# A change to a kernel

A Trainium2 kernel in raw Bass. Each change is traced through the code before it is run; then its result is given, and at the end why.

## The inputs

From the reference program:

~~~python
D_MODEL = 1024
BATCH = 1
SEQ = 256
DEPTH = 1
PLE_DIM = 256
HEAD_DIM = 64
FOX_HEADS = 8
RWKV_HEADS = 8
FOX_WIDTH = FOX_HEADS * HEAD_DIM
RWKV_WIDTH = RWKV_HEADS * HEAD_DIM
MIX_WIDTH = FOX_WIDTH + RWKV_WIDTH
Q_BLOCK = 128
DECAY_LORA = 64
ICLR_LORA = 64
GATE_LORA = 128
FOX_IN = 4 * FOX_WIDTH + FOX_HEADS
RWKV_IN = 3 * RWKV_WIDTH + DECAY_LORA + ICLR_LORA + GATE_LORA
IN_WIDTH = FOX_IN + RWKV_IN
FOX_SPLIT_IDX = (FOX_WIDTH, 2 * FOX_WIDTH, 3 * FOX_WIDTH, 4 * FOX_WIDTH)
RWKV_SPLIT_IDX = (RWKV_WIDTH, 2 * RWKV_WIDTH, 3 * RWKV_WIDTH,
                  3 * RWKV_WIDTH + DECAY_LORA, 3 * RWKV_WIDTH + DECAY_LORA + ICLR_LORA)
N_EXPERTS = 32
TOP_K = 4
EXPERT_FF = 1024
SWIGLU_LIMIT = 7.0
SWIGLU_ALPHA = 1.702
MOE_BLOCK = 256
NORM_EPS = 1e-6
GN_EPS = 64e-5
kernel_name = "fox_rwkv7_hybrid_moe_ple_block"
~~~

The reference program's inputs, by name, type and shape:

~~~text
x: float32 [1, 256, 1024]
p: float32 [1, 1, 256, 256]
mix_norm: float32 [1, 1024]
w_in: float32 [1, 1024, 3848]
fox_f_bias: float32 [1, 8]
fox_q_norm: float32 [1, 64]
fox_k_norm: float32 [1, 64]
rwkv_mu: float32 [1, 1792]
rwkv_w0: float32 [1, 512]
rwkv_w2: float32 [1, 64, 512]
rwkv_a0: float32 [1, 512]
rwkv_a2: float32 [1, 64, 512]
rwkv_g2: float32 [1, 128, 512]
rwkv_k_k: float32 [1, 512]
rwkv_k_a: float32 [1, 512]
rwkv_r_k: float32 [1, 8, 64]
rwkv_ln_w: float32 [1, 512]
rwkv_ln_b: float32 [1, 512]
w_out: float32 [1, 1024, 1024]
moe_norm: float32 [1, 1024]
w_router: float32 [1, 1024, 32]
b_router: float32 [1, 32]
w_gu: float32 [1, 32, 1024, 2048]
b_gu: float32 [1, 32, 2048]
w_down: float32 [1, 32, 1024, 1024]
b_down: float32 [1, 32, 1024]
ple_norm: float32 [1, 1024]
w_ple_gate: float32 [1, 1024, 1024]
w_ple_proj: float32 [1, 256, 1024]
final_norm: float32 [1024]
~~~

## The kernel

This version passes the check below. Parts that the changes do not touch are left out, as marked.

~~~python
from contextlib import ExitStack
import concourse.bass as bass
from concourse import mybir
F32 = mybir.dt.float32
F16 = mybir.dt.float16
I32 = mybir.dt.int32
ALU = mybir.AluOpType
ACT = mybir.ActivationFunctionType
AX = mybir.AxisListType
P = 128
D = 1024
SEQ = 256
TB = SEQ // P
KD = D // P
# ... lines 15 to 33 left out
NSLOT = 6
PW = 512
# ... lines 36 to 42 left out
Z_PIECE = [0] * 2 + [1] * 4 + [2] * 4 + [3] * 4 + [4] * 4 + [5] * 4 + [6] * 4
NZ = len(Z_PIECE)
# ... lines 45 to 99 left out
    elif kind == "u":
        mixv += [f"u{n}"]
    elif kind == "d":
        mixv += [f"s{n}"]
    elif kind in ("x", "y"):
        mixa += [f"{kind}{n}"]
DVE_STEPS = (["init", "hn0", "hn1"] + [f"hT{k}" for k in range(0, KD, 2)]
             + [f"sh{n}" for n in range(6)] + ["ksq", "scan"] + [f"sh{n}" for n in range(6, 10)] + ["kmax", "kk", "bprod"]
             + [f"sh{n}" for n in range(10, 14)] + ["tildes"]
             + mixv + ["wr", "cent", "vsq", "mix", "xo00", "xo01", "half0", "T00", "xo10", "half1", "T01", "xo11",
                       "sel0", "sel1", "rt", "top", "gr", "rr", "rrT", "valid", "oh", "tabs"])
ACT_STEPS = (["ssq0", "rstd0", "ssq1", "rstd1"] + [f"hT{k}" for k in range(1, KD, 2)]
             + [f"z{n}" for n in range(6)] + ["lz", "z6", "swaa"] + [f"z{n}" for n in range(7, 10)] + ["nk", "exps", "g"]
             + [f"z{n}" for n in range(10, 18)] + mixa
             + ["gsd", "sq00", "sq01", "rx0", "sq10", "T10", "sq11", "T11", "rx1", "lex", "pp0", "pp2", "grT"])
def fox_rwkv7_moe_ple(nc, t, out):
    with ExitStack() as ctx:
        def sb(name, shape, dt=F32):
            return ctx.enter_context(nc.sbuf_tensor(name, shape, dt))
        def sem(name):
            return ctx.enter_context(nc.semaphore(name))
        PS = ctx.enter_context(nc.psum_tensor("PS", [P, 8, 512], F32))
        PSF = PS[:, :, :].rearrange("p b n -> p (b n)")
        ring = sb("ring", [P, NSLOT, KD * PW])
        con = sb("con", [P, NCONST])
        prm = sb("prm", [P, NPARAM])
        xq = sb("xq", [P, TB * D])
        hT = sb("hT", [P, KD, SEQ])
        B = sb("B", [P, 15, D])
        FG = sb("FG", [P, NJ, SEQ])
        FV = sb("FV", [P, TB, FOXW])
        rz = sb("rz", [P, 4, SEQ + 4])
        LZ = sb("LZ", [P, 2, SEQ])
        lora = sb("lora", [P, 2 * FOXW])
        wff = sb("wff", [P, KD, NHEAD])
        wr = sb("wr", [P, KD, NE])
        brt = sb("brt", [P, NE])
        S = sb("S", [P, 2, NJ * HD])
        XU = sb("XU", [P, 2, NJ * HD])
        WC = sb("WC", [P, NJ * NC])
        col = sb("col", [P, 32])
        epsc = sb("epsc", [P, 4])
        EI = sb("EI", [1, 64], I32)
        RI = sb("RI", [P, IW, TB])
        GI = sb("GI", [P, IW, TB])
        bT = FG[:, :, :].rearrange("p a b -> p (a b)")[0:2 * NE, :]
        def c_(name):
            return con[:, CONST[name][0]:CONST[name][1]]
        def p_(name, i=0):
            a = PARAM[name][0] + i
            return prm[:, a:a + 1]
        ident = prm[:, PARAM["ident"][0]:PARAM["ident"][1]]
        def flat(i):
            return B[:, PLACE[i], :]
        def b4(i):
            return flat(i).rearrange("p (j t) -> p j t", j=NJ)
        def b16(i):
            return flat(i).rearrange("p (g c) -> p g c", g=NJ * NC)
        def bank(b, w=512):
            return PS[:, b, 0:w]
        def banks16(b):
            return PSF[:, b * 512:b * 512 + 1024].rearrange("p (g c) -> p g c", g=16)
        def two(b):
            return PSF[:, b * 512:b * 512 + 1024]
        xs = xq[:, :].rearrange("p (b d) -> p b d", b=TB)
        QT = xq[:, 0:D].rearrange("p (j t) -> p j t", j=NJ)
        KT = xq[:, D:2 * D].rearrange("p (j t) -> p j t", j=NJ)
        scale_x = [B[:, PLACE[b], 0:P] for b in range(TB)]
        AR = B[:, PLACE[10]:PLACE[10] + 2, :].rearrange("p a n -> p (a n)").rearrange("p (g s c) -> p g s c", g=16, s=2)
        rzf = rz[:, :, :].rearrange("p a b -> p (a b)")[:, 0:1024]
        att = [a[:, 0:768].rearrange("p (h n) -> p h n", h=2) for a in (rzf, lora)]
        attT = flat(1)[:, 0:768]
# ... lines 172 to 177 stand in the diff
        gate, junk = ring[:, 0, 0:2 * D], ring[:, 1, :]
        wproj0 = hT[:, :, :].rearrange("p a b -> p (a b)")[:, 0:2 * PW].rearrange("p (k n) -> p k n", k=2)
        wproj1 = LZ[:, :, :].rearrange("p a b -> p (a b)"), lora[:, 0:PW]
        pTt = XU[:, :, :].rearrange("p a n -> p (a n)").rearrange("p (k t) -> p k t", k=2)
        ht2 = hT[:, :, :].rearrange("p a b -> p (a b)")
        bdn = con[:, CONST["blk"][0]:CONST["blk"][0] + D]
        e_g, e_s, e_l, e_act = (ht2[:, 512 * a:512 * a + 512] for a in range(4))
        fv2 = FV[:, :, :].rearrange("p a b -> p (a b)")
        tmp8 = fv2[0:8, 0:768].rearrange("p (s t) -> p s t", s=3)
        def z_bank(n):
            return 2 if n == NZ + 2 else n % 4
        xT, aT = fv2[:, 0:512], fv2[:, 512:1024]
        PM = rzf[:, 0:TB * SLOTS].rearrange("p (b t) -> p b t", b=TB)
        PG = rzf[:, 128:128 + 2 * TB * SLOTS].rearrange("p (b t) -> p b t", b=TB)
        GTs = rzf[:, 512:768]
        OHB = rzf[0:2 * NE, 768:768 + SLOTS]
        ysb = B[:, 14, 0:512]
        Xg = B[:, 14, 512:1024]
        LG = S[:, 1, 0:72].rearrange("p (b e) -> p b e", b=TB)
        LGR = S[:, 1, 72:144].rearrange("p (b e) -> p b e", b=TB)
        TOP = S[:, 1, 144:160].rearrange("p (b n) -> p b n", b=TB)
        CK = LZ[:, :, :].rearrange("p a b -> p (a b)")[:, 0:3 * P]
        SCORES = (6, 0, 6, 0)
        STATE_X, STATE_U, STATE_D, STATE_Y = (4 * 512 + SEQ * n for n in (0, 1, 0, 2))
        R = S[:, 0, :].rearrange("p (s e) -> p s e", e=NE)
        RR = aT.rearrange("p (s e) -> p s e", e=NE)
        RRT, GRT = lora[:, 0:SEQ], lora[:, SEQ:2 * SEQ]
        SEL4 = lora[:, 2 * SEQ:3 * SEQ].rearrange("p (b n) -> p b n", b=TB)
        OH = lora[:, 768:768 + IW]
        EF = lora[:, 848:848 + IW]
        s_x = [sem(f"x{b}_landed") for b in range(TB)]
        s_prm = sem("parameters_landed")
        s_in = sem("constants_landed")
        s_aux = sem("small_weights_landed")
        s_slot = [sem(f"slot{i}_landed") for i in range(NSLOT)]
# ... lines 213 to 220 stand in the diff
        s_gf = sem("final_gain_landed")
        s_pe = sem("tensor_steps_done")
        s_dve = sem("vector_steps_done")
        s_act = sem("scalar_steps_done")
        s_vl = sem("vector_op_done")
        s_al = sem("scalar_op_done")
        s_used = sem("expert_pieces_used")
        s_sel = sem("selection_built")
        s_ohb = sem("expert_one_hot_built")
        s_gath = sem("tokens_gathered")
        s_xg = sem("gathered_tokens_in_sbuf")
        s_xtp = sem("gathered_tokens_transposed")
        s_xT = sem("transposed_tokens_in_sbuf")
        s_gtp = sem("gate_matrix_transposed")
        s_gt = sem("gate_matrix_in_sbuf")
        s_glu = sem("glu_clamped")
        s_sig = sem("glu_sigmoid_done")
        s_eact = sem("expert_activation_done")
        s_atp = sem("activation_transposed")
        s_aT = sem("transposed_activation_in_sbuf")
        s_ysb = sem("expert_output_in_sbuf")
        s_scat = sem("expert_output_added")
        s_tpe = sem("tail_tensor_steps_done")
        s_tdve = sem("tail_vector_steps_done")
        s_tact = sem("tail_scalar_steps_done")
        s_out = sem("output_stored")
        def value(names):
            return {n: i + 1 for i, n in enumerate(names)}
        pe_at = value(PE_STEPS)
        dve_at, act_at = value(DVE_STEPS), value(ACT_STEPS)
        TPE_STEPS = ["s0", "s1", "pl1", "t00", "t01", "t10", "gate0", "t11", "gate1", "gate2", "gate3", "gate4"]
        TDVE_STEPS = ["x300", "x301", "hT00", "x310", "x311", "hT10", "half0", "half1",
                      "gp0", "x40", "gp1", "x41", "part0", "gp2", "x42", "gain01", "gp3", "x43", "gain10", "sum1", "part1",
                      "gp4", "x44", "sq4", "out11", "out00"]
        TACT_STEPS = ["hT01", "sq00", "sq01", "ln0", "rstd0", "hT11", "sq10", "sq11", "ln1", "rstd1", "gate0", "sq0",
                      "gate1", "sq1", "gate2", "sq2", "gate3", "sq3", "gate4", "lnA", "lnB", "rstdB", "out10", "out01"]
        tpe_at, tdve_at, tact_at = value(TPE_STEPS), value(TDVE_STEPS), value(TACT_STEPS)
        tables = {"dve": (DVE_STEPS, s_dve), "act": (ACT_STEPS, s_act), "pe": (PE_STEPS, s_pe),
                  "tdve": (TDVE_STEPS, s_tdve), "tact": (TACT_STEPS, s_tact), "tpe": (TPE_STEPS, s_tpe)}
        done = dict.fromkeys(tables, 0)
        def finish(ins, who, name):
            names, s = tables[who]
            assert names[done[who]] == name, (who, names[done[who]], name)
            done[who] += 1
            ins.then_inc(s, 1)
        block = ctx.enter_context(nc.Block())
        @block.sync
        def _(sp):
            sp.dma_start(xs[:, 0, :], t["x"][:, 0:D]).then_inc(s_x[0], 16)
            sp.dma_start(prm[:, :], t["prm"]).then_inc(s_prm, 16)
            sp.dma_start(xs[:, 1, :], t["x"][:, D:2 * D]).then_inc(s_x[1], 16)
            def piece(n, src, cols):
                sp.dma_start(ring[:, n % NSLOT, 0:KD * cols], src).then_inc(s_slot[n % NSLOT], 16)
            for n in range(NSLOT):
                piece(n, t[f"wz{n}"], ZP[n][1])
                if n == 1:
                    sp.dma_start(con[:, :], t["con"]).then_inc(s_in, 16)
                    sp.dma_start(lora[:, :], t["lora"]).then_inc(s_aux, 16)
                    sp.dma_start(wff[:, :, :], t["wff"].rearrange("p (k n) -> p k n", k=KD)).then_inc(s_aux, 16)
# ... lines 280 to 286 stand in the diff
            piece(6, t["wz6"], PW)
            after(5)
            piece(7, t["wz7"], PW)
            after(9)
            first_item(2)
            after(13)
            first_item(3)
            after(17)
            sp.dma_start(ring[:, 4, :], t["wo"][0]).then_inc(s_slot[4], 16)
            after(21)
            sp.dma_start(ring[:, 5, :], t["wo"][1]).then_inc(s_slot[5], 16)
            after(23)
            first_item(0)
            after(NZ + 2)
            first_item(1)
# ... lines 302 to 328 stand in the diff
            sp.wait_ge(s_dve, dve_at["tabs"])
            pairs = sp.value_load(EI[0:1, NITEM + 2:NITEM + 3], min_val=NE // 2 - 2, max_val=NITEM // 2 - 2)
            last_pair = pairs + 1
# ... lines 332 to 358 stand in the diff
            sp.wait_ge(s_used, 12 * last_pair + 6)
            sp.dma_start(gfin, t["gfin"]).then_inc(s_gf, 16)
            def store(b, q):
                sp.dma_start(out[:, b, q * PW:(q + 1) * PW], xs[:, b, q * PW:(q + 1) * PW]).then_inc(s_out, 16)
            sp.wait_ge(s_tact, tact_at["out10"])
            store(1, 0)
            sp.wait_ge(s_tdve, tdve_at["out11"])
            store(1, 1)
            sp.wait_ge(s_tact, tact_at["out01"])
            store(0, 1)
            sp.wait_ge(s_tdve, tdve_at["out00"])
            store(0, 0)
            sp.wait_ge(s_out, 16 * 4)
        @block.tensor
        def _(pe):
            def fin(mm, name):
                finish(mm, "pe", name)
            blk = c_("blk")
            pe.wait_ge(s_prm, 16)
            for b in range(TB):
                pe.wait_ge(s_x[b], 16)
                pe.wait_ge(s_dve, dve_at[f"hn{b}"])
                for k in range(KD):
                    mm = pe.matmul(PS[:, k, b * P:(b + 1) * P], xs[:, b, k * P:(k + 1) * P], scale_x[b], start=True, stop=True)
                    if b == TB - 1:
                        fin(mm, f"hT{k}")
            pe.wait_ge(s_act, act_at[f"hT{KD - 1}"])
            pe.wait_ge(s_dve, dve_at[f"hT{KD - 2}"])
            def z(n, halves=(0, 1)):
                if n >= 4 and 0 in halves:
                    pe.wait_ge(s_act, act_at[f"z{n - 4}"])
                    if n in (NZ - 2, NZ - 1):
                        pe.wait_ge(s_act, act_at["qln"])
                    elif n == NZ - 3:
                        pe.wait_ge(s_act, act_at["kln"])
                    elif n > NZ:
                        pe.wait_ge(s_act, act_at["kln"])
                        pe.wait_ge(s_act, act_at[f"z{NZ - 3}"])
                piece = Z_PIECE[n] if n < NZ else 7
                first = n >= NZ or n == 0 or Z_PIECE[n - 1] != piece
                if first and n != NZ:
                    pe.wait_ge(s_slot[piece % NSLOT], 16 * (piece // NSLOT + 1))
                if n == NZ:
                    pe.wait_ge(s_aux, 64)
                width = ZP[piece][1]
                w = ring[:, piece % NSLOT, 0:KD * width].rearrange("p (k c) -> p k c", k=KD)
                at = (n - Z_PIECE.index(piece)) * P if n < NZ else 0
                for k in range(4 * halves[0], 4 * halves[-1] + 4):
                    flags = dict(start=(k == 0), stop=(k == KD - 1))
                    if n < NZ:
                        mm = pe.matmul(bank(z_bank(n), SEQ), w[:, k, at:at + P], hT[:, k, :], **flags)
                    elif n == NZ:
                        mm = pe.matmul(PS[0:NHEAD, z_bank(n), 0:SEQ], wff[:, k, :], hT[:, k, :], **flags)
                    else:
                        b = n - NZ - 1
                        mm = pe.matmul(bank(z_bank(n)), hT[:, k, b * P:(b + 1) * P], w[:, k, :], **flags)
                if 1 in halves:
                    fin(mm, f"z{n}")
            def sums(b0, src, name):
                for j in range(NJ):
                    mm = pe.matmul(PS[:, b0 + j // 2, (j % 2) * SEQ:(j % 2 + 1) * SEQ], blk, src[:, j, :],
                                   start=True, stop=True)
                fin(mm, name)
            for n in range(7):
                z(n)
            pe.wait_ge(s_act, act_at["lz"])
            pe.wait_ge(s_aux, 64)
            for j in range(NJ):
                cols = slice((j % 2) * SEQ, (j % 2 + 1) * SEQ)
                pe.matmul(PS[:, 4 + j // 2, cols], lora[0:64, j * P:(j + 1) * P], LZ[0:64, 0, :], start=True, stop=True)
                mm = pe.matmul(PS[:, 6 + j // 2, cols], lora[64:P, j * P:(j + 1) * P], LZ[64:P, 0, :],
                               start=True, stop=True)
            fin(mm, "uwua")
# ... lines 432 to 441 left out
            def half(h2):
                return slice(64 * h2, 64 * h2 + 64)
            def per_head(*products, n=CH):
                for g in range(16):
                    for b0, lhs, rhs, turned in products:
                        for h2 in range(2):
                            f = PSF[half(h2 ^ turned), b0 * 512 + g * n:b0 * 512 + (g + 1) * n]
                            mm = pe.matmul(f, lhs(half(h2), g), rhs(half(h2), g), start=True, stop=True)
# ... lines 450 to 511 left out
            def heads(kind, j):
                both = [(2 * j + h2, slice(64 * h2, 64 * h2 + 64)) for h2 in range(2)]
                if kind == "sc":
# ... lines 515 to 521 left out
                    for h2, (h, rows) in enumerate(both):
                        r = slice(rows.start, rows.start + 8)
# ... lines 524 to 550 left out
            def state(kind, c):
                def both(at, pairs):
                    for j in range(NJ):
                        g = j * NC + c
                        for i, (lhs, rhs) in enumerate(pairs):
                            for h2 in range(2):
                                rows = half(h2)
                                mm = pe.matmul(PSF[rows, at + j * 64:at + (j + 1) * 64], lhs(rows, g, j), rhs(rows, g, j),
# ... lines 559 to 597 left out
            def w_out(b, q, ks):
                w = ring[:, 4 + q, :].rearrange("p (k c) -> p k c", k=KD)
# ... lines 600 to 645 left out
            def project_late(b):
                for k in range(2):
                    mm = pe.matmul(bank(6 + b), pTt[:, k, b * P:(b + 1) * P], wproj1[k], start=(k == 0), stop=(k == 1))
                if b == 1:
                    finish(mm, "tpe", "pl1")
            pe.wait_ge(s_dve, dve_at["sel0"])
            pe.matmul(PS[:, 4, 0:NE], c_("tri"), R[:, 2, :], start=True, stop=True)
            pe.matmul(PS[:, 4, NE:2 * NE], c_("ones")[:, 0:P], R[:, 2, :], start=True, stop=False)
            pe.wait_ge(s_ple, 32)
            project(0, 0)
            project(0, 1)
            pe.wait_ge(s_dve, dve_at["sel1"])
            fin(pe.matmul(PS[:, 4, NE:2 * NE], c_("tri"), R[:, 3, :], start=False, stop=True), "rank")
            project(1, 0)
            def rows4(i):
                return RR[:, i:i + 4, :].rearrange("p a b -> p (a b)")
            def overflow_rows():
                pe.wait_ge(s_act, act_at["pp2"])
                pe.wait_ge(s_dve, dve_at["rr"])
                for b in range(TB):
                    mm = pe.transpose(PS[:, 2, b * P:(b + 1) * P], rows4(4 * b), ident)
                fin(mm, "rrT")
                for b in range(TB):
                    mm = pe.transpose(PS[:, 3, b * P:(b + 1) * P], rows4(8 + 4 * b), ident)
                fin(mm, "grT")
                for b in range(TB):
                    mm = pe.matmul(PS[:, 5, 0:1], SEL4[:, b, :], c_("ones")[:, 0:1], start=(b == 0), stop=(b == 1))
                fin(mm, "count")
            def overflow_places():
                pe.wait_ge(s_dve, dve_at["valid"])
                fin(pe.matmul(PS[:, 0, 0:1], c_("tri"), col[:, 20:21], start=True, stop=True), "pos")
            def overflow_tables():
                pe.wait_ge(s_dve, dve_at["oh"])
                pe.wait_ge(s_act, act_at["grT"])
                for b in range(TB):
                    mm = pe.matmul(PS[:, 4, b * 64:b * 64 + IW], RRT[:, b * P:(b + 1) * P], OH, start=True, stop=True)
                fin(mm, "ri")
                for b in range(TB):
                    mm = pe.matmul(PS[:, 2, b * 64:b * 64 + IW], GRT[:, b * P:(b + 1) * P], OH, start=True, stop=True)
                fin(mm, "gi")
                pe.matmul(PS[:, 1, 0:IW], c_("eval"), OH, start=True, stop=True)
                fin(pe.matmul(PS[0:1, 1, NITEM + 1:NITEM + 2], col[:, 21:22], c_("ones")[:, 0:1], start=True, stop=True), "ei")
            def start_sums():
                pe.wait_ge(s_bd, 16)
                for b in range(TB):
                    for q in range(2):
                        rows = slice(NE * (2 * q + b), NE * (2 * q + b) + NE)
                        pe.matmul(bank(2 * q + b), GRT[rows, b * P:(b + 1) * P], bdn[rows, q * 512:(q + 1) * 512],
                                  start=True, stop=True)
            def gather(n):
                pe.wait_ge(s_sel, n)
                for b in range(TB):
                    for h in range(2):
                        mm = pe.matmul(PS[64 * h:64 * h + 64, 6, :], PM[:, b, :], xs[:, b, 512 * h:512 * h + 512],
                                       start=(b == 0), stop=(b == TB - 1))
                mm.then_inc(s_gath, 1)
            def turn(n):
                pe.wait_ge(s_xg, n)
                for c in range(4):
                    mm = pe.transpose(PS[:, 6, c * P:(c + 1) * P], Xg[:, c * P:(c + 1) * P], ident)
                mm.then_inc(s_xtp, 1)
            def scatter():
                for b in range(TB):
                    for q in range(2):
                        rows = slice(64 * q, 64 * q + 64)
                        mm = pe.matmul(bank(2 * q + b), GTs[rows, b * P:(b + 1) * P], ysb[rows, :],
                                       start=False, stop=False, skip_group_check=True)
                mm.then_inc(s_scat, 1)
            def scatter_last():
                for b in range(TB):
                    for q in range(2):
                        rows = slice(64 * q, 64 * q + 64)
# ... lines 718 to 732 stand in the diff
                                       start=(first and k == 0), stop=(q % 2 == 1 and k == 3))
                mm.then_inc(s_used, 1)
            def half_of(T):
                return lambda k: T[:, k % 4 * P + k // 4 * SLOTS:k % 4 * P + k // 4 * SLOTS + SLOTS]
            x_of, act_of = half_of(xT), half_of(aT)
            def item(i, odd, first=False, last=False):
                pe.wait_ge(s_ohb, i + 1)
                pe.wait_ge(s_xT, i + 1)
                for h in range(2):
                    for s in range(2):
                        pe.matmul(PS[64 * h:64 * h + 64, 6 + s, :], OHB[NE * s:NE * s + NE, :],
                                  bT[NE * s:NE * s + NE, 512 * h:512 * h + 512], start=True, stop=False)
                def former():
                    pe.wait_ge(s_ysb, i)
                    pe.wait_ge(s_gt, i)
                    scatter()
                def gate_matrix():
                    pe.wait_ge(s_glu, i + 1)
                    for b in range(TB):
                        mm = pe.transpose(PS[:, 5, b * P:(b + 1) * P], PG[:, b, :], ident)
                    mm.then_inc(s_gtp, 1)
                for q in range(4):
                    if last and q == 3:
                        former()
                        gate_matrix()
                    product(i, odd, q, 6 + q // 2, x_of, False)
                    if first and q < 3:
                        (overflow_rows, overflow_places, overflow_tables)[q]()
                if not first and not last:
                    former()
                if not last:
                    gate_matrix()
                if last:
                    pe.wait_ge(s_ple1, 32)
                    project_late(0)
                pe.wait_ge(s_eact, i + 1)
                for c in range(4):
                    mm = pe.transpose(PS[:, 7, c * P:(c + 1) * P], e_act[:, c * P:(c + 1) * P], ident)
                mm.then_inc(s_atp, 1)
# ... lines 772 to 778 stand in the diff
            gather(1)
            project(1, 1)
            turn(1)
            pe.wait_ge(s_bt, 16)
            item(0, False, first=True)
            pe.wait_ge(s_dve, dve_at["tabs"])
            start_sums()
            item(1, True)
            pairs = pe.value_load(EI[0:1, NITEM + 2:NITEM + 3], min_val=NE // 2 - 2, max_val=NITEM // 2 - 2)
            last_pair = pairs + 1
            with pe.Fori(0, pairs) as p:
                item(2 * p + 2, False)
                item(2 * p + 3, True)
            item(2 * last_pair, False)
            last_item = 2 * last_pair + 1
            item(last_item, True, last=True)
            pe.wait_ge(s_ysb, last_item + 1)
            pe.wait_ge(s_gt, last_item + 1)
            scatter_last()
            project_late(1)
            def last_transposes(b, q):
                pe.wait_ge(s_tdve, tdve_at[f"x3{b}{q}"])
                for k in range(4):
                    a = (4 * q + k) * P
                    mm = pe.transpose(PS[:, 4 + q, k * P:(k + 1) * P], xs[:, b, a:a + P], ident)
                finish(mm, "tpe", f"t{b}{q}")
            def gates(b, q, ks, c0=0, c1=PW):
                w = wgate[:, q, :].rearrange("p (k c) -> p k c", k=KD)
                for k in ks:
                    mm = pe.matmul(PS[:, 2 * q + b if c0 == 0 else 4, 0:c1 - c0], hT[:, k, b * P:(b + 1) * P], w[:, k, c0:c1],
                                   start=(k == 0), stop=(k == KD - 1))
                return mm
            last_transposes(0, 0)
            last_transposes(0, 1)
            pe.wait_ge(s_gate[0], 16)
            pe.wait_ge(s_tdve, tdve_at["hT00"])
            gates(0, 0, fox)
            last_transposes(1, 0)
            pe.wait_ge(s_tact, tact_at["hT01"])
            finish(gates(0, 0, rwkv), "tpe", "gate0")
            last_transposes(1, 1)
            pe.wait_ge(s_gate[1], 16)
            finish(gates(0, 1, range(KD)), "tpe", "gate1")
            pe.wait_ge(s_tdve, tdve_at["hT10"])
            pe.wait_ge(s_tact, tact_at["hT11"])
            finish(gates(1, 0, range(KD)), "tpe", "gate2")
            finish(gates(1, 1, range(KD), 0, 256), "tpe", "gate3")
            finish(gates(1, 1, range(KD), 256, 512), "tpe", "gate4")
        @block.scalar
        def _(act):
            chain = [0]
            def link(ins):
                chain[0] += 1
                ins.then_inc(s_al, 1)
                act.wait_ge(s_al, chain[0])
            def fin(ins, name):
                finish(ins, "act", name)
            def pe_done(name):
                act.wait_ge(s_pe, pe_at[name])
            eps = epsc[:, 0:1]
            act.wait_ge(s_dve, dve_at["init"])
            def inverse_root(dst, ss, bias):
                link(act.activation(dst, ss, ACT.Ln, bias=bias, scale=1.0 / D))
                return act.activation(dst, dst, ACT.Exp, scale=-0.5)
            act.preload_act_table_set("natural_log_exp_and_others")
            for b in range(TB):
                act.wait_ge(s_x[b], 16)
                fin(act.activation(hT[:, 4 * b:4 * b + 4, :].rearrange("p a b -> p (a b)"), xs[:, b, :], ACT.Square,
                                   accum_out=col[:, b:b + 1]), f"ssq{b}")
                act.wait_ge(s_act, act_at[f"ssq{b}"])
                fin(inverse_root(col[:, 4 + b:5 + b], col[:, b:b + 1], eps), f"rstd{b}")
            act.preload_act_table_set("sigmoid_and_others")
            act.wait_ge(s_prm, 16)
# ... lines 852 to 879 left out
            for j in range(NJ):
                cols = slice((j % 2) * SEQ, (j % 2 + 1) * SEQ)
# ... lines 882 to 897 left out
            def rsqrt(dst, src, eps_col):
                link(act.activation(dst, src, ACT.Ln, bias=eps_col, scale=1.0 / HD))
# ... lines 900 to 962 left out
            def rms(b):
                act.wait_ge(s_dve, dve_at[f"half{b}"])
# ... lines 965 to 991 left out
            def item(i, last=False):
# ... lines 993 to 996 left out
                if not last:
                    gathered(i + 2)
                act.wait_ge(s_used, 6 * i + 6)
# ... lines 1000 to 1005 left out
            item(last_item, last=True)
            def fin_t(ins, name):
                finish(ins, "tact", name)
            def square(name, n, src, at):
                fin_t(act.activation(junk[:, at:at + src.shape[-1]], src, ACT.Square, accum_out=col[:, n:n + 1]), name)
# ... lines 1011 to 1019 left out
            def root(name, dst, ss, bias):
                fin_t(act.activation(dst, ss, ACT.Ln, bias=bias, scale=1.0 / D), f"ln{name}")
                act.wait_ge(s_tact, tact_at[f"ln{name}"])
                fin_t(act.activation(dst, dst, ACT.Exp, scale=-0.5), f"rstd{name}")
            def gated(g, b, c0, c1, bank_, at):
                act.wait_ge(s_tpe, tpe_at[f"gate{g}"])
                fin_t(act.activation(gate[:, b * D + c0:b * D + c1], PS[:, bank_, at:at + c1 - c0],
# ... lines 1027 to 1052 left out
            fin_t(act.activation(col[:, 14:15], col[:, 21:22], ACT.Ln, bias=col[:, 18:19], scale=1.0 / D), "lnA")
            act.wait_ge(s_tdve, tdve_at["sq4"])
            fin_t(act.activation(col[:, 15:16], col[:, 24:25], ACT.Ln, bias=col[:, 19:20], scale=1.0 / D), "lnB")
# ... lines 1056 to 1060 left out
            fin_t(act.activation(xs[:, 0, PW:D], xs[:, 0, PW:D], ACT.Copy, scale=col[:, 14:15]), "out01")
        @block.vector
        def _(v):
# ... lines 1064 to 1138 left out
            def normalise(off, name, scale, step):
                link(tt(xq[:, off:off + D], xq[:, off:off + D], rzf, ALU.mult))
                fin(v.tensor_scalar(xq[:, off:off + D], xq[:, off:off + D], p_(name), scale, ALU.mult, ALU.mult), step)
# ... lines 1142 to 1145 left out
            for kind, n in MIX_ORDER:
# ... lines 1147 to 1151 left out
                elif kind == "qsq":
                    act_done("z17")
                    fin(tt(rzf, xq[:, 0:D], xq[:, 0:D], ALU.mult), "qsq")
# ... lines 1155 to 1160 left out
                elif kind == "qn":
                    act_done("qrs")
                    normalise(0, "qn", HD ** -0.5, "qn")
                    fin(tt(rzf, xq[:, D:2 * D], xq[:, D:2 * D], ALU.mult), "ksqf")
                elif kind == "kn":
                    act_done("krs")
                    normalise(D, "kn", 1.0, "kn")
# ... lines 1168 to 1246 left out
            def half_mean(b):
                act_done(f"sq{b}0")
                fin(v.tensor_scalar(col[:, 6 + b:7 + b], col[:, 2 * b:2 * b + 1], 1.0 / D, EPS, ALU.mult, ALU.add), f"half{b}")
# ... lines 1250 to 1269 left out
            def tab(T, i, b):
                return T[:, i, b:b + 1] if isinstance(i, int) else T[:, bass.ds(i, 1), b]
# ... lines 1272 to 1276 left out
            def one_hot(i):
                e = float(i) if isinstance(i, int) else EF[0:2 * NE, bass.ds(i, 1)]
# ... lines 1279 to 1333 left out
            def item(i, first=False, last=False):
                v.wait_ge(s_gath, i + 1)
                if not last:
# ... lines 1337 to 1340 left out
                if first:
                    overflow_places()
                v.wait_ge(s_used, 6 * i + 2)
                if not last:
                    one_hot(i + 1)
                v.tensor_scalar(e_g, bank(6), LIMIT, None, ALU.min).then_inc(s_glu, 1)
                if first:
# ... lines 1348 to 1350 left out
                if first:
                    overflow_tables()
                v.wait_ge(s_used, 6 * i + 4)
# ... lines 1354 to 1358 left out
                if not first:
                    v.wait_ge(s_scat, i)
                v.tensor_copy(GTs, PS[:, 5, 0:SEQ]).then_inc(s_gt, 1)
                if not last:
                    gathered_turned(i + 2)
            base = chain[0] + 2
            item(0, first=True)
# ... lines 1366 to 1369 left out
            item(last_item, last=True)
# ... lines 1371 to 1388 left out
            for b in range(TB):
                v.wait_ge(s_tact, tact_at[f"sq{b}0"])
                fin_t(v.tensor_scalar(col[:, 12 + b:13 + b], col[:, 2 * b:2 * b + 1], 1.0 / D, EPS, ALU.mult, ALU.add), f"half{b}")
            def gated(g, b, c0, c1):
                sig = gate[:, b * D + c0:b * D + c1]
# ... lines 1394 to 1408 left out
            fin_t(v.tensor_scalar(col[:, 18:19], col[:, 20:21], 1.0 / D, EPS, ALU.mult, ALU.add), "part0")
# ... lines 1410 to 1413 left out
            gated(3, 1, 512, 768)
            v.wait_ge(s_tact, tact_at["sq2"])
            apply_gain(1, 0, "gain10")
            v.wait_ge(s_tact, tact_at["sq3"])
            fin_t(tt(col[:, 19:20], col[:, 22:23], col[:, 23:24], ALU.add), "sum1")
            fin_t(v.tensor_scalar(col[:, 19:20], col[:, 19:20], 1.0 / D, EPS, ALU.mult, ALU.add), "part1")
            gated(4, 1, 768, 1024)
            last = xs[:, 1, 768:1024]
            fin_t(v.scalar_tensor_tensor(out=gate[:, 0:256], in0=last, scalar=1.0, in1=last, op0=ALU.mult, op1=ALU.mult,
                                         accum_out=col[:, 24:25]), "sq4")
            v.wait_ge(s_tact, tact_at["rstdB"])
            scaled(1, 1, "out11")
            scaled(0, 0, "out00")
def constants(np):
    con = np.zeros((P, NCONST), np.float32)
    def put(name, a):
        con[:, CONST[name][0]:CONST[name][1]] = a
    p, f = np.arange(P)[:, None], np.arange(P)[None, :]
    s, t = (p % CH), np.arange(CH)[None, :]
    put("blk", p // HD == f // HD)
    put("inclT", s <= t)
    put("strictT", s < t)
    for k in range(6):
        put(f"m{k}T", ((s ^ t) >> k == 1) & (t > s))
    put("m0", ((s ^ t) == 1) & (s > t))
    put("eye", s == t)
    put("causal", np.where(f <= p, 0.0, -1e30))
    put("reset", np.broadcast_to(np.arange(SEQ)[None, :] % CH != 0, (P, SEQ)))
    put("tri", p < f)
    put("ones", 1.0)
    put("iota_s", FAR + np.arange(2 * SLOTS)[None, :] % SLOTS)
    h = np.arange(NHEAD)[None, :]
    put("delta", (p % 64 == h) | (p % 64 == h + 32))
    put("iota_i", np.arange(IW)[None, :])
    c = p // NE
    put("thr", np.where(c == 0, -1, SLOTS * c))
    put("eval", p % NE)
    put("far", -SLOTS * (f // NE))
    return con
def kernel(**inputs):
    import numpy as np
    import concourse.bacc as bacc
    from concourse.bass_utils import run_bass_kernel_spmd as run
    a = {k: np.asarray(v) for k, v in inputs.items()}
    def chunks(w):
        n = w.shape[-1]
        return np.ascontiguousarray(w.reshape(-1, P, n).transpose(1, 0, 2).reshape(P, -1))
    def cols(w):
        return w.reshape(-1, P).T
    def rep(w):
        return np.ascontiguousarray(np.broadcast_to(w.reshape(1, -1), (P, w.size)))
    mu = a["rwkv_mu"][0]
    R_, K_, V_, L_ = mu[0:512], mu[512:1024], mu[1024:1536], mu[1536:1792]
    prm = np.zeros((P, NPARAM), np.float32)
    for name, w in [("mix", cols(a["mix_norm"][0])), ("moe", cols(a["moe_norm"][0])), ("ple", cols(a["ple_norm"][0])),
                    ("mu", cols(np.concatenate([L_, K_, R_, V_]))),
                    ("w0", cols(a["rwkv_w0"][0])), ("a0", cols(a["rwkv_a0"][0])), ("k_k", cols(a["rwkv_k_k"][0])),
                    ("k_a", cols(a["rwkv_k_a"][0])), ("r_k", cols(a["rwkv_r_k"][0].reshape(-1))),
                    ("ln_w", cols(a["rwkv_ln_w"][0])), ("ln_b", cols(a["rwkv_ln_b"][0])),
                    ("qn", np.tile(a["fox_q_norm"][0], 2)[:, None]), ("kn", np.tile(a["fox_k_norm"][0], 2)[:, None])]:
        prm[:, PARAM[name][0]:PARAM[name][1]] = w
    prm[0:NHEAD, PARAM["fb"][0]] = a["fox_f_bias"][0]
    prm[:, PARAM["ident"][0]:PARAM["ident"][1]] = np.eye(P)
    w_in = a["w_in"][0]
    host = {"x": chunks(a["x"][0]), "con": constants(np), "prm": prm,
            "lora": np.concatenate([np.concatenate([a["rwkv_w2"][0], a["rwkv_a2"][0]], 0), a["rwkv_g2"][0]], 1),
            "wff": chunks(w_in[:, 4 * FOXW:4 * FOXW + NHEAD]), "wr": chunks(a["w_router"][0]),
            "brt": rep(a["b_router"]), "gfin": rep(a["final_norm"]),
            "pT": chunks(a["p"][0, 0].T), "wproj": np.stack([chunks(a["w_ple_proj"][0][:, q * PW:(q + 1) * PW]) for q in range(2)]),
            "wo": np.stack([chunks(a["w_out"][0][:, q * PW:(q + 1) * PW]) for q in range(2)]),
            "wgate": np.stack([chunks(a["w_ple_gate"][0][:, q * PW:(q + 1) * PW]) for q in range(2)])}
    for n, (c0, w) in enumerate(ZP):
# ... lines 1486 to 1492 stand in the diff
    arrays, t = {}, {}
    for name, w in host.items():
# ... lines 1495 to 1500 stand in the diff
    return r.results[0]["out_0"].reshape(1, SEQ, D)
~~~

## The check

Each version is built for the chip and then run in the instruction-level simulator with its race detector on. The run must end, and the outputs must be finite and agree with the reference within bounds. A version can fail by a data race, a semaphore race, a deadlock, NaN or inf, wrong values, a read of memory that it has not written, or a refusal by the build. The simulator fills memory that was never written with NaN and refuses most reads of bytes that still belong to an earlier tile. The race detector takes semaphore waits and drains, with what follows from them, as order. Queue order serves between TensorE's matmuls and transposes, except in the row-tile case below; on another engine it does not order a compute instruction's write after an earlier compute instruction's read, whatever the distance. It also counts as data races, when nothing orders them, two engines on one PSUM bank and 32-partition quadrant, reads included; two matmuls from different row tiles of one tiling mode into one bank and quadrant; and two Pool instructions in which different Q7 cores both read or both write the same 16 partitions, the cores being counted from each operand's start partition. A wait on an engine's compute instruction covers its earlier compute instructions. Most reads of SBUF or PSUM bytes last written under another tensor's name are refused, padding included.

## Change 1, to the kernel above

~~~diff
--- before.py
+++ after.py
@@ -172,6 +172,7 @@
         mixT = hT
         PP = B[:, 12:14, :]
         extra = [B[:, 4 * a:4 * a + 4, :].rearrange("p a n -> p (a n)") for a in range(NEXTRA)]
+        extra34 = B[:, 0:8, :].rearrange("p a n -> p (a n)")
         h2T = B[:, 12:14, :].rearrange("p a n -> p (a n)").rearrange("p (k t) -> p k t", k=KD)
         wgate = ring[:, 3:5, :]
         gfin = ring[:, 5, 0:D]
@@ -213,8 +214,9 @@
         s_bd = sem("b_down_landed")
         s_x2 = sem("x_again_landed")
         s_bt = sem("expert_bias_landed")
-        s_we = [sem(f"expert_piece{q}_landed") for q in range(6)]
-        s_odd = [sem(f"odd_expert_piece{q}_landed") for q in range(3, 6)]
+        s_up = [sem("expert_pieces01_landed"), sem("expert_piece2_landed")]
+        s_down = [sem("expert_pieces34_landed"), sem("expert_piece5_landed")]
+        s_odd = [sem("odd_expert_pieces34_landed"), sem("odd_expert_piece5_landed")]
         s_ple = sem("layer_projection_landed")
         s_ple1 = sem("layer_projection_second_half_landed")
         s_gate = [sem(f"gate_weights{q}_landed") for q in range(2)]
@@ -280,7 +282,9 @@
                     sp.dma_start(wr[:, :, :], t["wr"].rearrange("p (k n) -> p k n", k=KD)).then_inc(s_aux, 16)
                     sp.dma_start(brt[:, :], t["brt"]).then_inc(s_aux, 16)
             def first_item(q):
-                sp.dma_start(ring[:, q, :], t["we"][0, q]).then_inc(s_we[q], 16)
+                src = t["we"][(0, 0, 1, 2, 2, 3)[q]][0]
+                half = slice(0, 4 * D) if q in (0, 2, 3, 5) else slice(4 * D, 8 * D)
+                sp.dma_start(ring[:, q, :], src[:, half]).then_inc((s_up if q < 3 else s_down)[int(q in (2, 5))], 16)
             def after(n):
                 sp.wait_ge(s_pe, pe_at[f"z{n}"])
             after(1)
@@ -302,27 +306,29 @@
             sp.wait_ge(s_pe, pe_at[f"sc{NPAIR - 1}"])
             sp.dma_start(xq[:, :], t["x"]).then_inc(s_x2, 16)
             sp.wait_ge(s_pe, pe_at[f"y{NC - 1}"])
-            for a in range(2):
-                sp.dma_start(extra[a], t["we"][1, 3 + a]).then_inc(s_odd[a], 16)
+            sp.dma_start(extra34, t["we"][2][1]).then_inc(s_odd[0], 16)
             sp.wait_ge(s_dve, dve_at[f"o{NPAIR - 1}"])
             sp.dma_start(bT, t["bT"]).then_inc(s_bt, 16)
             sp.wait_ge(s_pe, pe_at["var"])
             sp.dma_start(bdn, t["bdn"]).then_inc(s_bd, 16)
             sp.dma_start(pTt.rearrange("p k t -> p (k t)"), t["pT"]).then_inc(s_ple, 16)
             sp.wait_ge(s_dve, dve_at["mix"])
-            sp.dma_start(extra[2], t["we"][1, 5]).then_inc(s_odd[2], 16)
+            sp.dma_start(extra[2], t["we"][3][1]).then_inc(s_odd[1], 16)
             sp.wait_ge(s_pe, pe_at["xo10"])
             first_item(4)
             sp.wait_ge(s_pe, pe_at["xo11"])
             sp.dma_start(wproj0.rearrange("p k n -> p (k n)"), t["wproj"][0]).then_inc(s_ple, 16)
             first_item(5)
-            def place(q, odd):
-                return extra[q - 3] if odd and q >= 3 else ring[:, q, :]
-            def landed(q, odd):
-                return s_odd[q - 3] if odd and q >= 3 else s_we[q]
-            for q in range(6):
-                sp.wait_ge(s_used, q + 1)
-                sp.dma_start(place(q, q < 3), t["we"][1 if q < 3 else 2, q]).then_inc(landed(q, q < 3), 16)
+            def pieces(n):
+                return ring[:, n:n + 2, :].rearrange("p a n -> p (a n)")
+            PLACES = (pieces(0), ring[:, 2, :], pieces(3), ring[:, 5, :])
+            ODD_PLACES = (pieces(0), ring[:, 2, :], extra34, extra[2])
+            LAST = (1, 2, 4, 5)
+            def landed(m, odd):
+                return s_up[m] if m < 2 else (s_odd if odd else s_down)[m - 2]
+            for m in range(4):
+                sp.wait_ge(s_used, LAST[m] + 1)
+                sp.dma_start(PLACES[m], t["we"][m][1 if m < 2 else 2]).then_inc(landed(m, False), 16)
             sp.wait_ge(s_used, 7)
             for k in range(2):
                 sp.dma_start(wproj1[k], t["wproj"][1, :, k * PW:(k + 1) * PW]).then_inc(s_ple1, 16)
@@ -332,27 +338,38 @@
             EARLY = 4
             def weights(i, a=0):
                 return sp.value_load(EI[0:1, bass.ds(i + a, 1)], min_val=0, max_val=NE - 1)
-            def load(e, q, odd):
-                sp.dma_start(place(q, odd), t["we"][bass.ds(e, 1), q, :, :].rearrange("a p n -> (a p) n"))\
-                    .then_inc(landed(q, odd), 16)
+            def load(e, m, odd):
+                sp.dma_start((ODD_PLACES if odd else PLACES)[m], t["we"][m][bass.ds(e, 1), :, :].rearrange("a p n -> (a p) n"))\
+                    .then_inc(landed(m, odd), 16)
             def ahead(i, odd):
                 e, e_next = weights(i), weights(i, 1)
-                for q in range(6):
-                    sp.wait_ge(s_used, 6 * i + (q - 5))
-                    load(e if q < 3 else e_next, q, odd == (q < 3))
-            def in_turn(i, odd, qs=range(6)):
+                for m in range(4):
+                    sp.wait_ge(s_used, 6 * i + (LAST[m] - 5))
+                    load(e if m < 2 else e_next, m, odd == (m < 2))
+            def in_turn(i, odd, ms=range(4)):
                 e = weights(i)
-                for q in qs:
-                    sp.wait_ge(s_used, 6 * i + (q - 5 if q < 3 else q - 11))
-                    load(e, q, odd)
+                for m in ms:
+                    sp.wait_ge(s_used, 6 * i + (LAST[m] - 5 if m < 2 else LAST[m] - 11))
+                    load(e, m, odd)
+            def last_in_turn(i):
+                e = weights(i)
+                for m in range(2):
+                    sp.wait_ge(s_used, 6 * i + (LAST[m] - 5))
+                    load(e, m, True)
+                for a in range(2):
+                    sp.wait_ge(s_used, 6 * i + (a - 8))
+                    sp.dma_start(extra[a], t["we"][2][bass.ds(e, 1), :, 4 * D * a:4 * D * (a + 1)].rearrange("a p n -> (a p) n"))\
+                        .then_inc(s_odd[0], 16)
+                sp.wait_ge(s_used, 6 * i - 6)
+                load(e, 3, True)
             with sp.Fori(0, EARLY) as p:
                 ahead(2 * p + 2, False)
                 ahead(2 * p + 3, True)
-            in_turn(2 * EARLY + 2, False, range(3))
-            in_turn(2 * EARLY + 3, True)
+            in_turn(2 * EARLY + 2, False, range(2))
             with sp.Fori(EARLY, pairs) as p:
+                in_turn(2 * p + 3, True)
                 in_turn(2 * p + 4, False)
-                in_turn(2 * p + 5, True)
+            last_in_turn(2 * last_pair + 1)
             for q in range(2):
                 sp.wait_ge(s_used, 12 * last_pair + (q + 4))
                 sp.dma_start(wgate[:, q, :], t["wgate"][q]).then_inc(s_gate[q], 16)
@@ -718,15 +735,15 @@
                         mm = pe.matmul(bank(2 * q + b), GTs[rows, b * P:(b + 1) * P], ysb[rows, :],
                                        start=False, stop=False, skip_group_check=True)
                     finish(mm, "tpe", f"s{b}")
-            def product(i, odd, q, bank_, lhs, first):
+            def product(i, odd, q, bank_, lhs, first, last=False):
                 weights = extra[q - 3] if odd and q >= 3 else ring[:, q, :]
                 w = weights.rearrange("p (k h c) -> p k h c", k=4, h=2)
                 if q < 3:
-                    pe.wait_ge(s_we[q], 16 * i + 16)
+                    pe.wait_ge(s_up[q // 2], 16 * i + (32 if q < 2 else 16))
                 elif odd:
-                    pe.wait_ge(s_odd[q - 3], 8 * i + 8)
+                    pe.wait_ge(s_odd[q // 5], 8 * i + (24 if last and q == 4 else 8))
                 else:
-                    pe.wait_ge(s_we[q], 8 * i + 16)
+                    pe.wait_ge(s_down[q // 5], 8 * i + (32 if q < 5 else 16))
                 for k in range(4):
                     for h in range(2):
                         mm = pe.matmul(PS[64 * h:64 * h + 64, bank_, :], lhs(4 * (q % 2) + k), w[:, k, h, :],
@@ -772,7 +789,7 @@
                 if not last:
                     gather(i + 2)
                 pe.wait_ge(s_aT, i + 1)
-                product(i, odd, 4, 4, act_of, True)
+                product(i, odd, 4, 4, act_of, True, last)
                 if not last:
                     turn(i + 2)
                 product(i, odd, 5, 4, act_of, False)
@@ -1486,7 +1503,10 @@
         host[f"wz{n}"] = chunks(w_in[:, c0:c0 + w])
     gu = a["w_gu"][0].reshape(NE, 2, 4, P, 2, FF).transpose(0, 4, 1, 3, 2, 5).reshape(NE, 4, P, 4 * FF)
     dn = a["w_down"][0].reshape(NE, 2, 4, P, D).transpose(0, 1, 3, 2, 4).reshape(NE, 2, P, 4 * D)
-    host["we"] = np.concatenate([gu, dn], 1)
+    host["we01"] = np.concatenate([gu[:, 0], gu[:, 1]], -1)
+    host["we2"] = gu[:, 2]
+    host["we34"] = np.concatenate([gu[:, 3], dn[:, 0]], -1)
+    host["we5"] = dn[:, 1]
     host["bT"] = np.concatenate([a["b_gu"][0][:, 0:FF], a["b_gu"][0][:, FF:]], 0)
     host["bdn"] = np.tile(a["b_down"][0], (P // NE, 1))
     nc = bacc.Bacc("TRN2", target_bir_lowering=False, num_devices=1)
@@ -1495,6 +1515,7 @@
         w = np.ascontiguousarray(w)
         arrays[f"in_{name}"] = w
         t[name] = nc.dram_tensor(f"in_{name}", w.shape, mybir.dt.from_np(w.dtype), kind="ExternalInput").ap()
+    t["we"] = [t["we01"], t["we2"], t["we34"], t["we5"]]
     out = nc.dram_tensor("out_0", (SEQ, D), F32, kind="ExternalOutput").ap()
     fox_rwkv7_moe_ple(nc, t, out.rearrange("(b p) d -> p b d", p=P))
     r = run(nc, [arrays], core_ids=[0])
~~~

### Trace

1. The hunks, in order.
 - `extra34 = B[:, 0:8, :]`: a new view, flattened to 8192 columns over the bytes of `extra[0]` and `extra[1]`.
 - Semaphores: `s_we[0..5]` and the three `s_odd` become `s_up[2]`, `s_down[2]`, `s_odd[2]`.
 - `first_item(q)`: still one DMA per ring slot, with halves of the packed arrays as sources and shared semaphores.
 - SP early loads: `extra34` in one DMA, `extra[2]` on `s_odd[1]`, then four loads (m = 0..3) gated on `s_used`.
 - SP loops: `load`, `ahead`, `in_turn`, a new `last_in_turn`, and a shifted second loop.
 - `product`: new wait values and a `last` argument; `item` passes `last` for q = 4 only.
 - Host: `we01`, `we2`, `we34`, `we5`, and a list put in `t["we"]`.

2. Shapes. A slot has `KD * PW` = 8·512 = 4096 columns. `gu[:, 0]` is [32, 128, 4·FF] and `dn[:, 0]` is [32, 128, 4·D]. With `EXPERT_FF = 1024`, both last dims are 4096, so `we01` and `we34` are [32, 128, 8192]. `pieces(0)` is slots 0 and 1, `pieces(3)` slots 3 and 4, each 8192 wide. `extra34` is 8·1024 = 8192. In `first_item`, q = 0, 2, 3, 5 take columns 0:4096 and q = 1, 4 take 4096:8192 of arrays 0, 0, 1, 2, 2, 3. The `a p n -> (a p) n` form gives 128 by 8192 or 4096. Shapes close. `t["we"]` is set after the dram loop and before the kernel is traced, so the names exist.

3. New view's first writer. `extra34` is a view of `B`, the name `extra[0]` and `extra[1]` also use. Its first DMA stays behind `sp.wait_ge(s_pe, pe_at[f"y{NC - 1}"])`, the wait of the removed two loads, and covers the same eight rows. No byte is newly written there.

4. Item 0 waits. Does q = 0 start on a partial total? `s_up[0]` receives 16 from `first_item(0)` and 16 from `first_item(1)`; the wait for q < 2 is 16·0 + 32 = 32, the full total. The third increment, item 1's load, needs `s_used` ≥ 2 (LAST[0]+1), after that wait passed. `s_up[1]`: 16, wait 16. `s_down[0]`: slots 3 and 4 give 32, wait 32, and the next increment needs `s_used` ≥ 5. `s_down[1]`: 16 and 16. This closes, because every wait takes all that can be in flight.

5. Items 1, 2 and 3. The m loop loads item 1's up pieces: `s_up[0]` = 48 = 16·1 + 32, `s_up[1]` = 32. Item 1's down came early: `s_odd[0]` = 16 = 8·1 + 8, `s_odd[1]` = 16. Item 2's down goes to slots 3, 4 at `s_used` ≥ 5 and slot 5 at ≥ 6: `s_down[0]` = 48 = 8·2 + 32, `s_down[1]` = 32 = 8·2 + 16.
 `ahead(2, False)`: m = 0 needs 12 − 4 = 8, which is item 1's piece 1 (6+2). m = 1 needs 9. m = 2 needs 11, item 1's piece 4 (6+5), then loads item 3's down into ODD_PLACES since `odd == (m < 2)` is False == False. `s_odd[0]` = 32 = 8·3 + 8. Reuse is safe.

6. Does the loop shift lose or repeat an item? `ahead` runs i = 2..9, so ups reach item 9 and downs item 10. `in_turn(10, False, range(2))` adds item 10's ups. The loop from p = 4 loads items 11 and 12 first; the last trip, p = pairs − 1, loads 2·pairs + 1 and 2·pairs + 2. `last_in_turn(2 * last_pair + 1)` is 2·pairs + 3, the last item of the tensor engine. The minimum, pairs = 14, ends with items 29, 30 and then 31. Nothing is missing.

7. Deadlock in the order of SP waits? `in_turn(11)`: ups at 62 and 63, downs at 59 and 60. Item 10's pieces are issued beforehand, so the tensor engine can reach 63. `in_turn(12)` needs 68 and 69, then 65 and 66, with item 11 fully issued before. `last_in_turn(31)`: 182 and 183, then 178, 179, 180; item 30 is complete on the queue. No cycle appears.

8. The last item's down pieces, i = L = 31 when pairs = 14. Item L−2 uses piece 3 at 6·29+4 = 178 and piece 4 at 179. The new loop waits `6 * i + (a - 8)` = 178 and 179, so both buffers are free. It issues two DMAs, `extra[0]` and `extra[1]`, each with `.then_inc(s_odd[0], 16)`. Overwriting the previous item's weights closes.

9. Counts there. Odd items 1..29 gave 15·16 = 240 on `s_odd[0]`. The two halves carry it to 256 and 272. For q = 4 with `last`, the wait is 8·31 + 24 = 272, the full total. For q = 3 the call is `product(i, odd, q, 6 + q // 2, x_of, False)`: `last` keeps its default, and the wait is 8·31 + 8 = 256.

10. Can 256 be reached without `extra[0]` having landed? Is `extra[1]`'s DMA held back until q = 3 has waited? Its only gate is `s_used` ≥ 179, which is item 29's piece 4. By then SP has already passed its wait for 183 (item 30's piece 2), so both waits are already satisfied and the two DMAs go out one after the other. Item 31's q = 3 use makes `s_used` 190. Nothing between the two DMAs waits on `s_odd[0]`.
 Both are therefore in flight on one semaphore while a wait takes half the sum. The Trainium skill's page on DMA says completion is not FIFO per issuing engine, that each engine posts its own increment, and that with two DMAs sharing a semaphore a wait for the first can be filled by the second's early increments. So 16 increments drawn from either DMA satisfy 256.

11. Does another wait save that read? Before the last q = 3 stand `former()` and `gate_matrix()`, with waits on `s_ysb`, `s_gt`, `s_glu`: compute semaphores of item 30 and of this item's glu. None follows from the DMA into `extra[0]`. The q < 3 waits are on `s_up`, whose DMAs SP issued earlier; they say nothing about later ones. The full wait of 272 comes only at q = 4, after q = 3 has read `extra[0]`. The suspicion holds: the wait at 256 is ambiguous, and the read it guards is unordered.

12. Remaining places. `wgate` still goes to slots 3 and 4 at `12 * last_pair + 4` and `+ 5`, pieces 3 and 4 of the last even item, and the last odd item reads `extra`, so those slots are free. `s_odd[1]` at L: 15·16 + 16 = 256 = 8·31 + 8, a single DMA, unambiguous. `wproj1` and `gfin` waits are unaltered.

13. Weighing. Packing, counts, buffer reuse and loop bounds close. One fault stands: in `last_in_turn` two DMAs in flight share `s_odd[0]` while q = 3 waits for 8·i + 8, which increments of either DMA can meet. It is present for every value of `pairs`. The consequent unordered read of `extra[0]` is a data race by the same cause, but the wait itself is the first thing a detector meets. Wrong values would need unlucky timing. The forecast is a semaphore race.

Verdict before the run: it fails with a semaphore race (chance of passing: 10 in 100).

### Result

The version failed with a semaphore race.

~~~text
SemaphoreRace: PE (I-2553) waits for semaphore $118 odd_expert_pieces34_landed >= 256, which can be met by SP (I-398) (incremented it to 256) and also by SP (I-406) (incremented it to 272): on hardware the wait may pass after either.
~~~

## Trying a fix

Steps 9 to 11 already found this fault. PE (I-2553) is `product` at q = 3 of item 31, waiting for 256 on `odd_expert_pieces34_landed`; SP (I-398) and SP (I-406) are the two DMAs in `last_in_turn` that bring it to 256 and 272. The second half needs its own semaphore, which keeps the split.

~~~diff
--- before.py
+++ after.py
@@ -218,4 +218,5 @@
         s_down = [sem("expert_pieces34_landed"), sem("expert_piece5_landed")]
         s_odd = [sem("odd_expert_pieces34_landed"), sem("odd_expert_piece5_landed")]
+        s_last4 = sem("last_expert_piece4_landed")
         s_ple = sem("layer_projection_landed")
         s_ple1 = sem("layer_projection_second_half_landed")
@@ -360,5 +361,5 @@
                     sp.wait_ge(s_used, 6 * i + (a - 8))
                     sp.dma_start(extra[a], t["we"][2][bass.ds(e, 1), :, 4 * D * a:4 * D * (a + 1)].rearrange("a p n -> (a p) n"))\
-                        .then_inc(s_odd[0], 16)
+                        .then_inc((s_odd[0], s_last4)[a], 16)
                 sp.wait_ge(s_used, 6 * i - 6)
                 load(e, 3, True)
@@ -741,6 +742,8 @@
                 if q < 3:
                     pe.wait_ge(s_up[q // 2], 16 * i + (32 if q < 2 else 16))
+                elif last and q == 4:
+                    pe.wait_ge(s_last4, 16)
                 elif odd:
-                    pe.wait_ge(s_odd[q // 5], 8 * i + (24 if last and q == 4 else 8))
+                    pe.wait_ge(s_odd[q // 5], 8 * i + 8)
                 else:
                     pe.wait_ge(s_down[q // 5], 8 * i + (32 if q < 5 else 16))
~~~

`s_odd[0]` now ends at 256, raised there by `extra[0]` alone, and q = 3 waits for exactly that. `extra[1]` raises `s_last4` once to 16, and only the last q = 4 waits on it, so neither wait has a second source. The change had removed three semaphores, so one more should fit. The remaining risk is a second fault behind the first, in the shifted loops or an omitted line; the counts and reuse gates close on recount. Chance of passing: 88 in 100.

The patched version passed the check.

The patched version passed, so the run confirms that both waits are now unambiguous in the simulator; it was not run on a chip. The patch cures the fault: `s_odd[0]` and `s_last4` each have one DMA in flight when they are waited on. It gives up no overlap and no part of the change, and costs only one more semaphore. Letting the last q = 3 wait for the full 272 would also remove the ambiguity, but would hold that product until `extra[1]` has landed too (not run).

## Why change 1 failed

The Trainium skill's DMA page gives the rule: one semaphore per in-flight slot, since completion is not FIFO. The first passing kernel was protected by one semaphore per piece, in `s_odd[q - 3]`. A run on a chip could go wrong: the DMA page reports stale partitions in this situation on trn2, so q = 3 might read old weights (not run).

The trace in hindsight. Steps 9 and 10 decided it, and they hold. Recounted: waits 62, 63, 59, 60 for item 11; 182, 183, 178, 179, 180 for item 31; `s_used` 190 after item 31's q = 3. The awaited value 256 also fixes the last item at 31, hence 14 pairs in this run. The patched version, which keeps the loop shift and packing, settles the doubts of steps 2 to 7 as far as the simulator goes. The lines that define `NE` and `FF` and those that increment `s_ysb` are left out; steps 2, 6 and 11 take these by name.

To carry over. When transfers that had their own semaphores are merged onto one, find every place where the merged load is split again into two DMAs, and check that no wait there takes less than the total both can post, unless the increment it leaves out is ordered after the wait or after the increments it counts.
